# A change to a kernel

A Trainium2 kernel in Tile. Each change is traced through the code before it is run; then its result is given, and at the end why.

## The inputs

From the reference program:

~~~python
D_MODEL = 1024
BATCH = 1
SEQ = 512
DEPTH = 4
N_MIXERS = 4
EPS = 1e-6
CONV_WIDTH = 1024
CONV_K = 3
FOX_HEADS = 8
FOX_HEAD_DIM = 128
FOX_WIDTH = FOX_HEADS * FOX_HEAD_DIM
Q_BLOCK = 128
GDN_HEADS = 8
GDN_HEAD_DIM = 128
GDN_WIDTH = GDN_HEADS * GDN_HEAD_DIM
GDN_CONV_K = 4
GDN_CHUNK = 64
SWA_HEADS = 16
SWA_KV_HEADS = 4
SWA_GROUP = SWA_HEADS // SWA_KV_HEADS
SWA_HEAD_DIM = 64
SWA_WIDTH = SWA_HEADS * SWA_HEAD_DIM
SWA_KV_WIDTH = SWA_KV_HEADS * SWA_HEAD_DIM
WINDOW = 128
ROPE_THETA = 10000.0
N_CONV_LAYERS = (DEPTH + 3) // 4
N_FOX_LAYERS = (DEPTH + 2) // 4
N_GDN_LAYERS = (DEPTH + 1) // 4
N_SWA_LAYERS = DEPTH // 4
DEPTH_2 = 1
N_MEM = 256
SB_HEADS = 8
SB_HEAD_DIM = 64
SB_WIDTH = SB_HEADS * SB_HEAD_DIM
ML_HEADS = 4
ML_HEAD_DIM = 128
ML_WIDTH = ML_HEADS * ML_HEAD_DIM
ML_CONV = 4
ML_CHUNK = 128
XA_HEADS = 4
XA_HEAD_DIM = 128
XA_WIDTH = XA_HEADS * XA_HEAD_DIM
N_BRANCH = 3
D_FF = 2816
FF_CONV = 3
IN_TOTAL = sum(IN_SIZES)
_drawn_inputs = setup_inputs
def setup_inputs(seed=0):
    out = dict(first_inputs(seed))
    for name, value in second_inputs(seed + 1).items():
        if name != "x":
            out[name + "_2"] = value
    return out
def setup_inputs(seed=0):
    import zlib
    import numpy as np
    out = dict(_drawn_inputs(seed))
    spreads = {}
    factors = {'swa_sinks': 8.0,
     'g_mix_2': 4.313,
     'ml_conv_b_2': 64.0,
     'ml_b_i_2': 200.0,
     'ml_g_out_2': 34.358,
     'g_mem_2': 8.0,
     'xa_g_q_2': 8.0,
     'xa_g_k_2': 8.0,
     'g_ffn_2': 13.55,
     'ff_conv_b_2': 27.482}
    for name, (base, spread) in spreads.items():
        noise = np.random.default_rng([zlib.crc32(name.encode()), seed]).standard_normal(out[name].shape)
        drawn = base * np.exp(spread * noise) if base else spread * noise
        out[name] = __import__('jax').numpy.asarray(drawn.astype(out[name].dtype))
    for name, factor in factors.items():
        out[name] = (out[name] * factor).astype(out[name].dtype)
    return out
~~~

## The kernel

This version passes the check below. Parts that the changes do not touch are left out, as marked.

~~~python
import math
from collections import OrderedDict
from contextlib import ExitStack, contextmanager
import numpy as np
import concourse.bass as bass
from concourse import mybir
F32 = mybir.dt.float32
F32R = mybir.dt.float32r
BF16 = mybir.dt.bfloat16
I32 = mybir.dt.int32
AF = mybir.ActivationFunctionType
ALU = mybir.AluOpType
AX = mybir.AxisListType
PSUM = bass.MemoryType.PSUM
DRAM = bass.MemoryType.DRAM
P = 128
S = 512
D = 1024
NK = 8
NT = 4
EPS = 1e-6
NEG = -1e30
NW = 3
def fm_units(w, order):
    kk, n = w.shape
    u = w.reshape(kk // P, P, n // P, P).transpose(2, 1, 0, 3)
    u = u.reshape(n // P, P, kk)
    return u[np.asarray(order)]
def tm_units(w):
    kk, n = w.shape
    u = w.reshape(kk // 256, 2, P, n // 512, 512).transpose(3, 0, 2, 1, 4)
    return u.reshape(-1, P, 1024)
def small_units(w):
    kk, n = w.shape
    return w.reshape(kk // P, P, n).transpose(1, 0, 2).reshape(P, -1)
def head_rows(v):
    v = np.asarray(v)
    return np.tile(v, P // v.shape[0]).reshape(P, 1)
def cols_of(v):
    return np.asarray(v).reshape(-1, P).T
def rep_of(v):
    v = np.asarray(v).reshape(1, -1)
    return np.broadcast_to(v, (P, v.shape[1]))
def pack(inp):
# ... lines 45 to 131 left out
    cons = {
        "c": OrderedDict(
            ident=np.eye(P),
            ones=np.ones((P, P)),
            freq=np.tile(inv, (P, 1)),
# ... lines 137 to 167 left out
class Stream:
    def __init__(self, kb, look=NW - 1):
        self.kb, self.look = kb, look
        self.plan, self.ready, self.pos, self.done = [], [], 0, 0
        self.slot, self.unit = 0, None
    def add(self, src, n, base=0):
        for i in range(n):
            self.plan.append(src if n == 1 else src[base + i])
    def fetch(self):
        kb, nc = self.kb, self.kb.nc
        i = self.done
        self.done += 1
        n = self.plan[i].shape[-1]
        raw = kb.wp.tile([P, 1024], F32, tag="raw", name=f"raw{i}", bufs=3)[:, :n]
        nc.sync.dma_start(raw, self.plan[i])
        hi = kb.wp.tile([P, 1024], F32R, tag="whi", name=f"whi{i}", bufs=NW)[:, :n]
        lo = kb.wp.tile([P, 1024], F32R, tag="wlo", name=f"wlo{i}", bufs=NW)[:, :n]
        nc.scalar.copy(hi, raw)
        nc.vector.tensor_sub(lo, raw, hi.bitcast(F32))
        self.ready.append((hi, lo))
    def tile(self):
        if self.slot % 8 == 0:
            self.unit = self.next()
        c = slice(self.slot % 8 * P, (self.slot % 8 + 1) * P)
        self.slot += 1
        return self.unit[0][:, c], self.unit[1][:, c]
    def next(self):
        while self.done < min(self.pos + 1 + self.look, len(self.plan)):
            self.fetch()
        r = self.ready[self.pos]
        self.ready[self.pos] = None
        self.pos += 1
        return r
class KB:
    def __init__(self, ctx, tc, aps, off, coff):
        self.ctx, self.tc, self.nc, self.aps = ctx, tc, tc.nc, aps
        self.off, self.coff = off, coff
        pool = lambda *a, **k: ctx.enter_context(tc.tile_pool(*a, **k))
# ... lines 206 to 212 left out
        self.stage = ("pa", 4)
        nc = self.nc
        a = aps["cols"]
        self.cols = self.cp.tile([P, a.shape[1]], F32, name="cols")
# ... lines 217 to 221 left out
        self.nhalf = self.cp.tile([P, 16], F32, name="nhalf")
# ... lines 223 to 225 left out
        self.identb = self.cp.tile([P, P], BF16, name="identb")
        nc.vector.tensor_copy(self.identb, self.ident)
    def load_cons(self, grp, pool):
        a = self.aps[grp]
        t = pool.tile([P, -(-a.shape[1] // 16) * 16], F32, name=f"cons_{grp}")[:, :a.shape[1]]
        self.nc.gpsimd.dma_start(t, a)
        self.cons[grp] = t
    def col(self, key, j=None):
        o, n = self.off[key]
        return self.cols[:, o:o + n] if j is None else self.cols[:, o + j:o + j + 1]
    def con(self, key):
        grp, o, n = self.coff[key]
        return self.cons[grp][:, o:o + n]
    def n(self, s):
        self.uid += 1
        return f"{s}{self.uid}"
    @contextmanager
    def scope(self, cons=None, banks=5):
        old = self.lp, self.sp, self.pa, self.stage
        with ExitStack() as c:
            self.stage = ("pa", banks)
            if banks:
                self.pa = c.enter_context(self.tc.tile_pool(name=self.n("pa"), bufs=banks, space=PSUM))
            self.lp = c.enter_context(self.tc.tile_pool(name=self.n("lp"), bufs=2))
            self.sp = c.enter_context(self.tc.tile_pool(name=self.n("sp"), bufs=4))
            if cons:
                self.load_cons(cons, self.lp)
            yield
        self.lp, self.sp, self.pa, self.stage = old
    def big(self, name, dt=F32, bufs=2, shape=None):
        shape = list(shape or [P, S])
        if len(shape) > 2 or shape[1] % 16 == 0:
            return self.lp.tile(shape, dt, tag=name, name=self.n(name), bufs=bufs)
        n = shape[1]
        return self.lp.tile([shape[0], -(-n // 16) * 16], dt, tag=name, name=self.n(name), bufs=bufs)[:, :n]
    def glob(self, name, dt=F32, bufs=1):
        return self.ap.tile([P, S], dt, tag=name, name=self.n(name), bufs=bufs)
    def small(self, shape, name, bufs=4, dt=F32):
        return self.sp.tile(shape, dt, tag=name, name=self.n(name), bufs=bufs)
    def acc(self, name="pj"):
        return self.pj.tile([P, S], F32, tag="pj", name=self.n(name))
    def att(self, name="pa"):
        tag, bufs = self.stage
        return self.pa.tile([P, S], F32, tag=tag, name=self.n(name), bufs=bufs)
    def mm3(self, out, a, b, start, stop):
        nc = self.nc
        (ah, al), (bh, bl) = a, b
        nc.tensor.matmul(out, ah, bh, start=start, stop=False)
        nc.tensor.matmul(out, ah, bl, start=False, stop=False)
        self.last = nc.tensor.matmul(out, al, bh, start=False, stop=stop)
    def split(self, src, name, scale=None, bufs=8, new=None):
        nc = self.nc
        new = new or self.big
        hi = new(name + "h", F32R, bufs)
        lo = new(name + "l", F32R, bufs)
        if scale is None:
            nc.scalar.copy(hi, src)
            nc.vector.tensor_sub(lo, src, hi.bitcast(F32))
        else:
            nc.scalar.activation(hi, src, AF.Copy, scale=scale)
            nc.vector.scalar_tensor_tensor(lo, src, scale, hi.bitcast(F32), ALU.mult, ALU.subtract)
        return hi, lo
    def fm(self, h, nk=NK):
        wh, wl = self.W.next()
        ps = self.acc()
        for k in range(nk):
            c = slice(k * P, (k + 1) * P)
            self.mm3(ps, (wh[:, c], wl[:, c]), h[k], k == 0, k == nk - 1)
        return ps
    def fm_tiles(self, h):
        ps = self.acc()
        for k in range(len(h)):
            self.mm3(ps, self.W.tile(), h[k], k == 0, k == len(h) - 1)
        return ps
# ... lines 300 to 312 left out
    def norm_begin(self):
        self.h, self.sq = [], None
    def norm_chunk(self, x, gain):
        nc = self.nc
        self.h.append(self.split(x, "h", gain, new=self.glob))
        if self.sq is None:
            self.sq = s = self.glob("sqa")
        else:
            s = self.glob("sq")
        nc.scalar.activation(s, x, AF.Square)
        if s is self.sq:
            pass
        else:
            nc.vector.tensor_add(self.sq, self.sq, s)
    def rstd_col(self, sq, n, scale=None, nt=NT):
# ... lines 328 to 331 left out
        m = self.gs.tile([P, NT], F32, tag="ms", name=self.n("ms"))
# ... lines 333 to 338 left out
        rc = self.gs.tile([P, 16], F32, tag="rcol", name=self.n("rcol"), bufs=3)[:, :NT]
        nc.gpsimd.tensor_tensor(rc[:, :nt], m[:, :nt], self.nhalf[:, :nt], ALU.pow)
        return rc
    def col_bcast(self, rc, name):
        nc = self.nc
        dg = self.glob("sq")
        for t in range(NT):
            nc.vector.tensor_scalar_mul(dg[:, t * P:(t + 1) * P], self.ident, rc[:, t:t + 1])
        ps = self.att("bc")
        nc.tensor.matmul(ps, self.ones, dg, start=True, stop=True)
        b = self.glob(name)
        nc.scalar.copy(b, ps)
        return b
    def norm_end(self):
        self.rc = self.rstd_col(self.sq, D)
        self.rb = self.col_bcast(self.rc, "rb")
    def silu_z(self, bufs=3):
        nc = self.nc
        zps = self.fm(self.h)
        z = self.big("z", bufs=bufs)
        nc.vector.tensor_mul(z, zps, self.rb)
        nc.scalar.activation(z, z, AF.Silu)
        return z
    def silu_z_tanh(self, bufs=3):
        nc = self.nc
        zps = self.fm(self.h)
        z = self.big("z", bufs=bufs)
        nc.vector.scalar_tensor_tensor(z, zps, 0.5, self.rb, ALU.mult, ALU.mult)
        t = self.big("zt", bufs=2)
        nc.scalar.activation(t, z, AF.Tanh)
        nc.vector.scalar_tensor_tensor(z, t, 1.0, z, ALU.add, ALU.mult)
        return z
    def gate(self, y, z, col=None):
        nc = self.nc
        gg = self.big("gg", bufs=1)
        if col is None:
            nc.vector.tensor_mul(gg, y, z)
        else:
            nc.vector.scalar_tensor_tensor(gg, y, col, z, ALU.mult, ALU.mult)
        return self.split(gg, "g")
    def load_x(self, k):
        x = self.glob("x", bufs=3)
        self.nc.sync.dma_start(x, self.x[k])
        return x
    def out_proj(self, g, gain, scale=None):
        nc = self.nc
        self.norm_begin()
        new = [None] * NK
        for m in range(NK):
            x = self.load_x(m)
            if scale is not None:
                nc.vector.scalar_tensor_tensor(x, x, self.col("nwf", m), scale, ALU.mult, ALU.mult)
            ps = self.fm_tiles(g)
            nc.vector.tensor_add(x, ps, x)
            if gain is None:
                nc.sync.dma_start(self.aps["out"][m], x)
                continue
            new[m] = self.dp.tile([P, S], F32, name=self.n("xd"), tag="xd", bufs=16)
            nc.sync.dma_start(new[m], x)
            if gain == "nwf":
                self.norm_chunk_final(x, m)
            else:
                self.norm_chunk(x, self.col(gain, m))
        self.x = new
# ... lines 403 to 429 left out
    def bcast_rows(self, rows, n, name):
        nc = self.nc
        d = self.dp.tile([n, S], F32, name=self.n(name))
        nc.gpsimd.dma_start(d, rows)
        def get(r, bufs=2):
            b = self.big(name, bufs=bufs)
            nc.sync.dma_start(b, d[r:r + 1, :].to_broadcast([P, S]))
            return b
        return get
    def small_fm(self, n, h):
        hi, lo = self.W.next()
        ps = self.acc()
        for k in range(NK):
            c = slice(k * n, (k + 1) * n)
            self.mm3(ps[:n, :], (hi[:, c], lo[:, c]), h[k], k == 0, k == NK - 1)
        return ps
    def fox_layer(self):
# ... lines 447 to 449 left out
        H = 8
# ... lines 451 to 454 left out
        v = [[None] * NT for _ in range(2)]
        def values(half):
            ps = self.tm(h)
            for t in range(NT):
                v[half][t] = self.big("v", bufs=8)
                nc.scalar.activation(v[half][t], ps[t], AF.Copy, scale=rc[:, t:t + 1])
# ... lines 461 to 517 left out
    def neg_log_sigmoid(self, x, n):
        nc = self.nc
        a = self.big("la", bufs=1)
        nc.scalar.activation(a[:n], x[:n], AF.Abs)
        nc.scalar.preload_act_table_set("natural_log_exp_and_others")
        nc.scalar.activation(a[:n], a[:n], AF.Exp, scale=-1.0)
        nc.scalar.activation(a[:n], a[:n], AF.Ln, bias=1.0)
        nc.vector.tensor_scalar_min(x[:n], x[:n], 0.0)
        nc.vector.tensor_sub(a[:n], a[:n], x[:n])
        return a
    def conv_taps(self, u, key, j, n, name="y", bias=None, bufs=2):
        nc = self.nc
        y = self.big(name, bufs=bufs)
        if bias is None:
            nc.vector.tensor_scalar_mul(y, u[:, 0:S], self.col(f"{key}0", j))
        else:
            nc.vector.tensor_scalar(y, u[:, 0:S], self.col(f"{key}0", j), bias, ALU.mult, ALU.add)
        for t in range(1, n):
            nc.vector.scalar_tensor_tensor(y, u[:, t:t + S], self.col(f"{key}{t}", j), y, ALU.mult, ALU.add)
        return y
    def t4(self, src, name, dst=None):
        ps = self.att(name)
        for t in range(NT):
            c = slice(t * P, (t + 1) * P)
            self.nc.tensor.transpose(ps[:, c], src[:, c], self.ident)
        return ps
    def sumsq4(self, ps, name, tmp="sqs"):
        nc = self.nc
        s = self.big(tmp, bufs=1)
        nc.scalar.activation(s, ps, AF.Square)
        r = self.small([P, NT], name)
        nc.vector.tensor_reduce(r, s.rearrange("p (t d) -> p t d", t=NT), AX.X, ALU.add)
        return r
    def rsqrt_small(self, r, scale, eps, name, n=NT):
        nc = self.nc
        m = self.small([P, n], name + "m")
        nc.vector.tensor_scalar(m, r, scale, eps, ALU.mult, ALU.add)
        o = self.small([P, n], name)
        nc.gpsimd.tensor_tensor(o, m, self.nhalf[:, :n], ALU.pow)
        return o
    def gdn_layer(self):
        nc = self.nc
        self.stage = ("pa", 2)
        self.norm_end()
        h, rb, rc = self.h, self.rb, self.rc
        H = 8
        self.stage = ("pa", 2)
# ... lines 565 to 571 left out
        A = slice(32, 40)
# ... lines 573 to 607 left out
        def conv_silu(i, hd):
            ps = self.fm(h)
            u = us[(3 * hd + i) % 2]
            nc.vector.tensor_mul(u[:, 3:], ps, rb)
            y = self.conv_taps(u, "gw", i * 8 + hd, 4, f"y{i}", bufs=3)
            nc.scalar.activation(y, y, AF.Silu)
            return y, u[:, 3:]
        late = []
        def finish():
            on, z = late.pop()
            old, self.stage = self.stage, ("pc", 1)
            with self.tc.issue_after(self.last.ins):
                ot = self.t4(on, "ot")
            if z is not None:
                g.append(self.gate(ot, z, self.col("gon")))
            else:
                o = self.big("o", bufs=NZ)
                nc.scalar.activation(o, ot, AF.Copy, scale=self.col("gon"))
                os_.append(o)
            self.stage = old
        for hd in range(H):
            self.stage = ("pa", 2)
            G = Gb(hd, 2)
# ... lines 631 to 662 left out
            X = self.block_inverses(dc)
# ... lines 664 to 681 left out
            with self.tc.issue_after(self.last.ins):
                E = self.unit_inverse_T(dc, X)
# ... lines 684 to 725 left out
        self.stage = ("pa", 2)
# ... lines 727 to 729 left out
    def sumsq_fm(self, src, s):
        nc = self.nc
        nc.scalar.activation(s, src, AF.Square)
        ps = self.att("ss")
        for t in range(NT):
            nc.tensor.matmul(ps[:, t:t + 1], s[:, t * P:(t + 1) * P], self.ones[:, 0:1], start=True, stop=True)
        return ps[:, :NT]
    def block_inverses(self, N):
        nc = self.nc
        B = 16
# ... lines 740 to 744 left out
        half = self.con("half").rearrange("p (a b) -> p a b", a=2).unsqueeze(1).to_broadcast([P, NT, 2, B])
# ... lines 746 to 748 left out
        dd = self.dp.tile([P, NT * B], F32, name=self.n("dd"), tag="dd", bufs=2)
# ... lines 750 to 753 left out
        X = self.small([P, NT, B], "X", 2)
# ... lines 755 to 763 left out
    def unit_inverse_T(self, N, X):
# ... lines 765 to 768 left out
        for s in (16, 32, 64):
# ... lines 770 to 808 left out
            X = X2
        return X.rearrange("p t c -> p (t c)")
    def rope_tables(self):
        nc = self.nc
        with ExitStack() as c:
            tp = c.enter_context(self.tc.tile_pool(name="rope", bufs=1))
            pi = tp.tile([P, NT], I32, name="pos_i")
            nc.gpsimd.dma_start(pi, self.aps["pos"])
            pf = tp.tile([P, NT], F32, name="pos_f")
            nc.vector.tensor_copy(pf, pi)
            ang = tp.tile([P, NT, 32], F32, name="ang")
# ... lines 820 to 824 left out
            for name, quarter in (("sin", 0.0), ("cos", 0.25)):
                k = tp.tile([P, NT, 32], F32, name=f"k_{name}")
                r = self.cp.tile([P, NT, 32], F32, name=f"rope_{name}")
# ... lines 828 to 833 left out
                if quarter:
                    nc.vector.tensor_scalar_add(r, r, math.pi / 2)
                nc.vector.tensor_scalar(r, r, 3.1415925, -3.1415925, ALU.min, ALU.max)
                nc.scalar.activation(r, r, AF.Sin)
                setattr(self, "rope_" + name, r)
    def swa_layer(self):
        nc = self.nc
        self.stage = ("s", 3)
        self.norm_end()
        h, rb, rc = self.h, self.rb, self.rc
# ... lines 844 to 850 left out
        def rope(ps, t, n, outs):
            p3 = ps.rearrange("p (n d) -> p n d", n=n)
            a, b = self.big("ra", F32, 1, [P, n, 64]), self.big("rb", F32, 1, [P, n, 64])
            bc = lambda v: v.unsqueeze(1).to_broadcast([P, n, v.shape[1]])
            nc.vector.tensor_mul(a, p3, bc(cr[:, t]))
            nc.vector.tensor_mul(b[:, :, :32], p3[:, :, 32:], bc(sr[:, t, :32]))
            nc.vector.tensor_mul(b[:, :, 32:], p3[:, :, :32], bc(sr[:, t, 32:]))
            for o in outs:
                nc.vector.tensor_add(o, a, b)
# ... lines 860 to 869 left out
        for g in range(4):
# ... lines 871 to 873 left out
            k = self.big("kT", bufs=4)
            nc.scalar.copy(k, ps)
            kT.append(k)
        for half in range(2):
            ps = self.tm(h)
            qt = []
# ... lines 880 to 883 left out
            for j in range(4):
# ... lines 885 to 889 left out
                qT.append(q)
        band = self.con("band")
        sink = self.col("sink")
        g = []
        for p in range(8):
# ... lines 895 to 898 left out
            for n in range(NT):
                lo = P if n == 0 else 0
                self.stage = ("s", 3)
                ps = self.att("s")
                sb = self.big("s", bufs=8, shape=[P, 2, 256])
                for j in range(2):
                    r = slice(64 * j, 64 * j + 64)
                    o = ps[:, 256 * j + lo:256 * j + 256]
                    nc.tensor.matmul(o, q[r, n * P:(n + 1) * P], k[r, (n - 1) * P + lo:(n + 1) * P], start=True, stop=True)
                    nc.vector.tensor_tensor_reduce(sb[:, j, lo:], o, band[:, lo:], 1.0, -3e38, ALU.add, ALU.max, mx[:, n, j:j + 1])
                sx.append(sb)
            sk = sink[:, 2 * p:2 * p + 2].unsqueeze(1).to_broadcast([P, NT, 2])
            nm, es = self.small([P, NT, 2], "nm", 2), self.small([P, NT, 2], "es", 2)
            nc.vector.tensor_tensor(mx, mx, sk, ALU.max)
            nc.vector.tensor_sub(es, sk, mx)
            nc.vector.tensor_scalar_mul(nm, mx, -1.0)
            nc.scalar.activation(es, es, AF.Exp)
            for n in range(NT):
                lo = P if n == 0 else 0
                for j in range(2):
                    nc.scalar.activation(sx[n][:, j, lo:], sx[n][:, j, lo:], AF.Exp, bias=nm[:, n, j:j + 1], accum_out=sm[:, n, j:j + 1])
            nc.vector.tensor_add(sm, sm, es)
            ri = self.small([P, NT, 2], "ri", 2)
            nc.vector.reciprocal(ri, sm)
            self.stage = ("o", 1)
            ops = self.att("o")
            for n in range(NT):
                lo = P if n == 0 else 0
                nc.vector.tensor_mul(sx[n][:, :, lo:], sx[n][:, :, lo:], ri[:, n].unsqueeze(2).to_broadcast([P, 2, 256 - lo]))
            for m in range(NT):
                ne = min(2, NT - m)
                self.stage = ("pt", 1)
                ps = self.att("pt")
                for j in range(2):
                    for e in range(ne):
                        c = slice((2 * j + e) * P, (2 * j + e + 1) * P)
                        nc.tensor.transpose(ps[:, c], sx[m + e][:, j, (1 - e) * P:(2 - e) * P], self.ident)
                pt = self.big("pt", bufs=4, shape=[P, 2, 2, P])
                nc.scalar.copy(pt[:, :, :ne], ps.rearrange("p (j e q) -> p j e q", j=2, e=2)[:, :, :ne])
                for j in range(2):
                    nc.tensor.matmul(ops[64 * j:64 * j + 64, m * P:(m + ne) * P], vt[m][:, kv * 64:kv * 64 + 64], pt[:, j, :ne].rearrange("p e q -> p (e q)"),
                                     start=m == 0, stop=True, skip_group_check=True)
            g.append(self.gate(ops, z))
        self.mem_split(self.mp)
        self.out_proj(g, "nwf")
    def norm_chunk_final(self, x, m):
        nc = self.nc
        if m == 0:
            self.gg = self.cp.tile([P, 32], F32, name="gg_mix")[:, :NK]
# ... lines 948 to 951 left out
        nc.scalar.activation(s, x, AF.Square, scale=self.col("nwf", m))
# ... lines 953 to 957 left out
    def norm_end_final(self):
        nc = self.nc
        r1 = self.rstd_col(self.sq, D)
        r2 = self.rstd_col(self.sq2, D, r1)
        rc = self.gs.tile([P, 16], F32, tag="rcol", name=self.n("rcol"), bufs=3)[:, :NT]
        nc.vector.tensor_mul(rc, r1, r2)
        self.rc = rc
        self.rb = self.col_bcast(rc, "rb")
        self.rb1 = self.col_bcast(r1, "sqb")
    def mem_split(self, pool):
        nc = self.nc
        hi, lo = pool.tile([P, NK, 256], F32R, name="mem_hi"), pool.tile([P, NK, 256], F32R, name="mem_lo")
        self.mem_sq = ss = pool.tile([P, 256], F32, name="mem_sq")
        self.mem = [(hi[:, k], lo[:, k]) for k in range(NK)]
        for j in range(0, NK, 2):
            raw = self.glob("x", bufs=3)
# ... lines 974 to 976 left out
            for i in range(2):
                r, q, c = raw[:, i * 256:(i + 1) * 256], sq[:, i * 256:(i + 1) * 256], self.col("gmem", j + i)
                nc.scalar.activation(hi[:, j + i], r, AF.Copy, scale=c)
                nc.vector.scalar_tensor_tensor(lo[:, j + i], r, c, hi[:, j + i].bitcast(F32), ALU.mult, ALU.subtract)
                if j + i:
                    nc.vector.tensor_add(ss, ss, q)
                else:
                    nc.vector.tensor_copy(ss, q)
    def xa_memory(self):
        nc = self.nc
        self.kTm = self.big("kTm", F32, 1, [P, 4, 256])
        self.vm = [self.big("vm") for _ in range(2)]
        with self.scope(banks=2):
            h = self.mem
            rm = self.rstd_col(self.mem_sq, D, nt=2)
# ... lines 992 to 994 left out
            for t in range(2):
# ... lines 996 to 1002 left out
                for j in range(4):
                    c = slice(j * P, (j + 1) * P)
                    nc.scalar.activation(kn[:, c], ps[t][:, c], AF.Copy, scale=rk[:, j:j + 1])
                kt = self.t4(kn, "kt")
# ... lines 1007 to 1010 left out
    def xa_heads(self):
        nc = self.nc
        out = []
        with self.scope():
            for hd in range(4):
# ... lines 1016 to 1019 left out
                nc.scalar.activation(sq, q, AF.Square)
                self.stage = ("m", 1)
                ms = self.att("ms")
                for t in range(NT):
                    nc.tensor.matmul(ms[:, t:t + 1], sq[:, t * P:(t + 1) * P], self.ones[:, 0:1], start=True, stop=True)
                rq = self.rsqrt_small(ms[:, :NT], 1.0 / P, EPS, "rq")
                nc.vector.tensor_scalar_mul(rq, rq, 1.0 / math.sqrt(P))
                mx, sm = self.small([P, NT], "mx", 2), self.small([P, NT], "sm", 2)
                self.stage = ("s", 3)
                ss = []
                for a in range(2):
                    s = self.att("s")
                    for t in (2 * a, 2 * a + 1):
                        nc.tensor.matmul(s[:, (t % 2) * 256:(t % 2 + 1) * 256], q[:, t * P:(t + 1) * P], self.kTm[:, hd], start=True, stop=True)
                    nc.vector.tensor_reduce(mx[:, 2 * a:2 * a + 2], s.rearrange("p (t m) -> p t m", t=2), AX.X, ALU.max)
                    ss.append(s)
                nb = self.small([P, NT], "nb", 2)
                nc.vector.scalar_tensor_tensor(nb, mx, -1.0, rq, ALU.mult, ALU.mult)
                pr = self.big("p", F32, 2, [P, NT, 256])
                for t in range(NT):
                    nc.scalar.activation(pr[:, t], ss[t // 2][:, (t % 2) * 256:(t % 2 + 1) * 256], AF.Exp, bias=nb[:, t:t + 1], scale=rq[:, t:t + 1], accum_out=sm[:, t:t + 1])
                ri = self.small([P, NT], "ri", 2)
                nc.vector.reciprocal(ri, sm)
                for t in range(NT):
                    nc.vector.tensor_scalar_mul(pr[:, t], pr[:, t], ri[:, t:t + 1])
                self.stage = ("pt", 1)
                pts = []
                for mb in range(2):
# ... lines 1048 to 1050 left out
                    pt = self.big(f"pt{mb}")
                    nc.scalar.copy(pt, ps)
                    pts.append(pt)
                self.stage = ("m", 1)
                o = self.att("o")
                for mb in range(2):
                    nc.tensor.matmul(o, self.vm[mb][:, hd * P:(hd + 1) * P], pts[mb], start=mb == 0, stop=mb == 1)
                y = self.yp.tile([P, S], F32, tag="y", name=self.n("y"), bufs=12)
                nc.scalar.copy(y, o)
                out.append(y)
        return out
    def ml_heads(self):
# ... lines 1063 to 1065 left out
        H = 4
        with self.scope():
            self.stage = ("s", 3)
            ps = self.small_fm(36, h)
            A, F = slice(0, 4), slice(32, 36)
# ... lines 1071 to 1074 left out
            la = self.big("y1")
            nc.scalar.activation(la[F], xr[F], AF.Abs)
            nc.scalar.preload_act_table_set("natural_log_exp_and_others")
            nc.scalar.activation(la[F], la[F], AF.Exp, scale=-1.0)
            nc.scalar.activation(la[F], la[F], AF.Ln, bias=1.0)
            nc.vector.tensor_scalar_min(xr[F], xr[F], 0.0)
            nc.vector.tensor_sub(la[F], la[F], xr[F])
            nB = self.big("nB", bufs=1, shape=[4, S])
            nc.vector.tensor_tensor_scan(nB, self.ones[F, 0:1].to_broadcast([4, S]), la[F], 0.0, ALU.mult, ALU.add)
            rows = self.big("rows", bufs=1, shape=[36, S])
            nc.gpsimd.memset(rows, 0.0)
            nc.vector.tensor_add(rows[A], xr[A], nB)
            M = self.big("M", bufs=1, shape=[4, S])
            zero = self.small([P, 1], "zero", 1)
            nc.gpsimd.memset(zero, 0.0)
            nc.vector.tensor_tensor_scan(M, rows[A], zero[A].to_broadcast([4, S]), 0.0, ALU.max, ALU.max)
            nc.vector.tensor_sub(rows[F], nB, M)
            nc.vector.tensor_scalar_mul(M, M, -1.0)
# ... lines 1093 to 1098 left out
            guard = self.small([P, NT, 4], "guard", 1)
            nc.scalar.activation(guard, gc[:, :, 32:36], AF.Exp)
            gcol = self.small([P, 4], "gcol", 1)
            nc.vector.tensor_scalar_mul(gcol, self.col("mlg"), 0.5)
            causT = self.con("causT4").unsqueeze(1).to_broadcast([P, NT, P])
            v4 = lambda a: a.rearrange("p (t d) -> p t d", t=NT)
            v = []
# ... lines 1106 to 1114 left out
            for hd in range(H):
# ... lines 1116 to 1135 left out
                for b in range(NT):
                    w = S - b * P
                    dd = self.big(f"D{b}", shape=[P, w])
                    a = gc[:, b, hd:hd + 1]
                    nc.scalar.activation(dd[:, :P], nMd[:, b * P:(b + 1) * P], AF.Exp, bias=a)
                    if w > P:
                        nc.scalar.activation(dd[:, P:], nM[:, (b + 1) * P:], AF.Exp, bias=a)
                    self.stage = ("s", 3)
                    ps = self.att("s")
                    nc.tensor.matmul(ps[:, :w], k[:, b * P:(b + 1) * P], q[:, b * P:], start=True, stop=True)
                    nc.vector.scalar_tensor_tensor(dd, ps[:, :w], 0.25 / math.sqrt(128), dd, ALU.mult, ALU.mult)
                    ws.append(dd)
                hn = self.big("hn", bufs=1)
                for a in range(2):
                    self.stage = ("n", 1)
                    ps = self.att("num")
                    p3 = ps[:, :258].rearrange("p (t d) -> p t d", t=2)
# ... lines 1153 to 1155 left out
                    den = self.small([P, 2], "den", 2)
                    nc.scalar.activation(den, p3[:, :, 128], AF.Abs)
                    nc.vector.tensor_tensor(den, den, guard[:, 2 * a:2 * a + 2, hd], ALU.max)
                    rd = self.small([P, 2], "rd", 2)
                    nc.vector.reciprocal(rd, den)
                    ss = self.small([P, 2], "ss", 2)
                    jk = self.big("jk", F32, 1, [P, P])
                    for t in range(2):
                        nc.scalar.activation(jk, p3[:, t, :128], AF.Square, accum_out=ss[:, t:t + 1])
                    nc.vector.tensor_mul(ss, ss, rd)
                    nc.vector.tensor_mul(ss, ss, rd)
                    r = self.rsqrt_small(ss, 1.0 / P, EPS, "rn", 2)
                    nc.vector.tensor_mul(r, r, rd)
                    for t in range(2):
                        nc.scalar.activation(hn[:, (2 * a + t) * P:(2 * a + t + 1) * P], p3[:, t, :128], AF.Copy, scale=r[:, t:t + 1])
                self.stage = ("ht", 1)
                ht = self.t4(hn, "ht")
                nc.vector.tensor_scalar(og, og, 1.0, gcol[:, hd:hd + 1], ALU.add, ALU.mult)
                y = self.yp.tile([P, S], F32, tag="y", name=self.n("y"), bufs=12)
                nc.vector.tensor_mul(y, ht, og)
                out.append(y)
        return out
    def sb_heads(self):
        nc = self.nc
        h, rb, rc = self.h, self.rb, self.rc
        out = []
        with self.scope():
            self.stage = ("z", 4)
            maskb = self.big("maskb", BF16, 1, [P, P])
            nc.vector.tensor_copy(maskb, self.con("striT4"))
            ntri, nones = self.big("ntri", F32R, 1, [P, P]), self.big("nones", F32R, 1, [P, P])
            nc.vector.tensor_copy(ntri, self.con("ntri4"))
            nc.vector.tensor_scalar_mul(nones, self.ones, -1.0)
            rbq = self.big("rbq", bufs=1)
            nc.vector.tensor_scalar_mul(rbq, rb, 0.125)
            v = []
            ps = self.tm(h)
            for t in range(NT):
                a = self.big("v", bufs=4)
                nc.scalar.activation(a, ps[t], AF.Copy, scale=rc[:, t:t + 1])
                v.append(a)
            for p in range(4):
                qps, kps = self.fm(h), self.fm(h)
                q, k = self.big("q"), self.big("k")
                nc.vector.tensor_mul(q, qps, rbq)
                nc.vector.tensor_mul(k, kps, rb)
                qs, ks = self.split(q, "q", bufs=1), self.split(k, "k", bufs=1)
                self.stage = ("o", 1)
                ops = self.att("o")
                sps = [[None] * NT for _ in range(2)]
                for b in reversed(range(NT)):
                    w = S - b * P
                    wts = []
                    for j in range(2):
                        r = slice(64 * j, 64 * j + 64)
                        self.stage = ("z", 4)
                        z = self.att("z")
                        if b < 3:
                            self.mm3(z[:, :w], [x[r, b * P:(b + 1) * P] for x in ks], [x[r, b * P:] for x in qs], True, True)
                        else:
                            nc.tensor.matmul(z[:, :w], k[r, b * P:(b + 1) * P], q[r, b * P:], start=True, stop=True)
                        e = self.big("e", bufs=4, shape=[P, w])
                        first = nc.scalar.activation(e, z[:, :w], AF.Abs)
                        if b == NT - 1:
                            with self.tc.issue_after(first.ins):
                                nc.scalar.preload_act_table_set("natural_log_exp_and_others")
                        nc.scalar.activation(e, e, AF.Exp, scale=-1.0)
                        nc.scalar.activation(e, e, AF.Ln, bias=1.0)
                        nc.vector.scalar_tensor_tensor(e, z[:, :w], 0.0, e, ALU.max, ALU.add)
                        nc.vector.tensor_mul(e[:, :P], e[:, :P], self.con("stri014"))
                        hi, lo = self.big(f"sh{b}", F32R, 2, [P, w]), self.big(f"sl{b}", F32R, 2, [P, w])
                        nc.scalar.copy(hi, e)
                        nc.vector.tensor_sub(lo, e, hi.bitcast(F32))
                        sps[j][b] = (hi, lo)
                        for c in reversed(range(b, NT)):
                            u = ntri if c == b else nones
                            for part in sps[j][c]:
                                nc.tensor.matmul(z[:, (c - b) * P:w], u, part, start=False, stop=True, skip_group_check=True)
                        nc.tensor.matmul(z[:, :P], self.identb, maskb, start=False, stop=True, skip_group_check=True)
                        wt = self.big(f"w{b}", shape=[P, w])
                        nc.scalar.activation(wt, z[:, :w], AF.Exp)
                        wts.append(wt)
                    for j in range(2):
                        c = slice(p * P + 64 * j, p * P + 64 * j + 64)
                        nc.tensor.matmul(ops[64 * j:64 * j + 64, b * P:], v[b][:, c], wts[j], start=b == NT - 1, stop=True, skip_group_check=True)
                y = self.yp.tile([P, S], F32, tag="y", name=self.n("y"), bufs=12)
                nc.scalar.copy(y, ops)
                out.append(y)
        return out
    def mix_layer(self):
        nc = self.nc
        with self.scope("c4", banks=0):
            self.yp = self.lp
            self.xa_memory()
            with self.scope(banks=1):
                self.norm_end_final()
            ys = [None] * 3
            ys[2] = self.xa_heads()
            ys[1] = self.ml_heads()
            ys[0] = self.sb_heads()
            with self.scope(banks=0):
                ysp = [[self.split(y, f"y{i}", bufs=4) for y in yy] for i, yy in enumerate(ys)]
                mg = []
                for m in range(0, NK, 2):
                    gt = []
                    for j in range(2):
                        for b in range(3):
                            ps = self.fm(self.h)
                            t = self.big("gt", bufs=6)
                            nc.vector.tensor_mul(t, ps, self.rb)
                            nc.scalar.activation(t, t, AF.Tanh, scale=0.5)
                            gt.append(t)
                    acc = [self.yp.tile([P, S], F32, tag="y", name=self.n("acc"), bufs=12) for _ in range(2)]
                    for b in range(3):
                        for j in range(2):
                            ps = self.fm_tiles(ysp[b])
                            t = gt[3 * j + b]
                            if b == 0:
                                nc.vector.scalar_tensor_tensor(acc[j], t, 1.0, ps, ALU.add, ALU.mult)
                            else:
                                nc.vector.scalar_tensor_tensor(t, t, 1.0, ps, ALU.add, ALU.mult)
                                nc.gpsimd.tensor_add(acc[j], acc[j], t)
                    mg += acc
            with self.scope(banks=0):
                self.out_proj([self.split(a, "mg", 0.5) for a in mg], "gffn", self.rb1)
    def ffn_layer(self):
        nc = self.nc
        self.norm_end()
        us = [self.big(f"u{i}", F32, 1, [P, S + 2]) for i in range(3)]
        for u in us:
            nc.gpsimd.memset(u[:, 0:2], 0.0)
        g = []
        n = 0
        for j in range(22):
            ys = []
            for i in range(2):
                ps = self.fm(self.h)
                u = us[n % 3]
                n += 1
                nc.vector.tensor_mul(u[:, 2:], ps, self.rb)
                y = self.conv_taps(u, "ffw", i * 22 + j, 3, f"y{i}", self.col("ffb", i * 22 + j))
                ys.append(y)
            nc.scalar.activation(ys[1], ys[1], AF.Silu)
            nc.vector.tensor_mul(ys[0], ys[0], ys[1])
            def at(name, dt, bufs, n=j % 16):
                if name[-1] == "l":
                    return self.big(name, dt, bufs)
                return self.big(name, dt, bufs, [P, S + 16])[:, n:n + S]
            g.append(self.split(ys[0], "g", bufs=22, new=at))
        self.out_proj(g, None)
def build(tc, aps, off, coff, layers=range(6)):
    with ExitStack() as ctx:
        kb = KB(ctx, tc, aps, off, coff)
        nc = tc.nc
        W = kb.W
        plan = [[("w0", 0, 40)], [("w1", 0, 4), ("w1f", 0, 1), ("w1", 4, 36)], [("w2f", 0, 1), ("w2", 0, 40)], [("w3", 0, 28)],
                [("w4m", 0, 8), ("w4", 0, 4), ("w4f", 0, 1), ("w4", 4, 28), ("w5", 0, 44)], [("w6", 0, 66)]]
        for i, units in enumerate(plan):
            if i in layers:
                for n, at, k in units:
                    W.add(aps[n], k, at)
        kb.x = [aps["xT"][k] for k in range(NK)]
        kb.norm_begin()
        for k in range(NK):
            if k in (0, 2, 4):
                W.fetch()
            x = kb.load_x(k)
            if layers[0] == 4:
                kb.norm_chunk_final(x, k)
            else:
                kb.norm_chunk(x, kb.col(f"nw{layers[0]}" if layers[0] < 4 else "gffn", k))
        fns = [kb.conv_layer, kb.fox_layer, kb.gdn_layer, kb.swa_layer]
        for i in range(4):
            if i in layers:
                if i == 3:
                    kb.mp = ctx.enter_context(tc.tile_pool(name="mp", bufs=1))
                with kb.scope(f"c{i}" if i else None):
                    fns[i]()
            if i == 0:
                kb.rope_tables()
        if 4 in layers:
            if 3 not in layers:
                kb.mp = ctx.enter_context(tc.tile_pool(name="mp", bufs=1))
                kb.mem_split(kb.mp)
            kb.mix_layer()
        if 5 in layers:
            with kb.scope():
                kb.ffn_layer()
        else:
            for k in range(NK):
                nc.sync.dma_start(aps["out"][k], kb.x[k])
def kernel(**inputs):
# ... lines 1348 to 1350 left out
    arrays, off, coff = pack(inputs)
    nc = _bacc.Bacc("TRN2", target_bir_lowering=False, num_devices=1)
    aps = {}
    for k, v in arrays.items():
        aps[k] = nc.dram_tensor(f"in_{k}_dram", v.shape, mybir.dt.from_np(v.dtype), kind="ExternalInput").ap()
    aps["out"] = nc.dram_tensor("out_0_dram", (NK, P, S), F32, kind="ExternalOutput").ap()
    with _tile.TileContext(nc) as tc:
        build(tc, aps, off, coff)
    r = _run(nc, [{f"in_{k}_dram": v for k, v in arrays.items()}], core_ids=[0])
# ... lines 1360 to 1362 left out
~~~

## The check

Each version is built for the chip and then run in the instruction-level simulator with its race detector on. The run must end, and the outputs must be finite and agree with the reference within bounds. A version can fail by a data race, a semaphore race, a deadlock, NaN or inf, wrong values, a read of memory that it has not written, or a refusal by the build. The simulator fills memory that was never written with NaN and refuses most reads of bytes that still belong to an earlier tile. Tile gives a tile its slot at its first write; tiles of one tag take their slots in the order in which the code first writes them, while other ready work may be reordered; a deadlock over slots is found when the kernel is built.

## Change 1, to the kernel above

~~~diff
--- before.py
+++ after.py
@@ -1200,44 +1200,45 @@
                 nc.vector.tensor_mul(q, qps, rbq)
                 nc.vector.tensor_mul(k, kps, rb)
                 qs, ks = self.split(q, "q", bufs=1), self.split(k, "k", bufs=1)
-                self.stage = ("o", 1)
-                ops = self.att("o")
-                sps = [[None] * NT for _ in range(2)]
+                ops = self.pa.tile([P, S], F32, tag="o", name=self.n("o"), bufs=1)
+                sps = [None] * NT
                 for b in reversed(range(NT)):
                     w = S - b * P
-                    wts = []
+                    z2 = self.pa.tile([P, 2, S], F32, tag="z", name=self.n("z"), bufs=2)
+                    z = z2[:, :, :w]
+                    half = [slice(0, 64), slice(64, 128)]
+                    if b < 3:
+                        passes = ((0, 0), (0, 1), (1, 0))
+                        for i, (x, y) in enumerate(passes):
+                            for j, r in enumerate(half):
+                                nc.tensor.matmul(z[:, j], ks[x][r, b * P:(b + 1) * P], qs[y][r, b * P:], start=i == 0, stop=i == 2)
+                    else:
+                        for j, r in enumerate(half):
+                            nc.tensor.matmul(z[:, j], k[r, b * P:(b + 1) * P], q[r, b * P:], start=True, stop=True)
+                    e = self.big("e", bufs=2, shape=[P, 2, w])
+                    first = nc.scalar.activation(e, z, AF.Abs)
+                    if b == NT - 1:
+                        with self.tc.issue_after(first.ins):
+                            nc.scalar.preload_act_table_set("natural_log_exp_and_others")
+                    nc.scalar.activation(e, e, AF.Exp, scale=-1.0)
+                    nc.scalar.activation(e, e, AF.Ln, bias=1.0)
+                    nc.vector.scalar_tensor_tensor(e, z, 0.0, e, ALU.max, ALU.add)
+                    nc.vector.tensor_mul(e[:, :, :P], e[:, :, :P], self.con("stri014").unsqueeze(1).to_broadcast([P, 2, P]))
+                    hi, lo = self.big(f"sh{b}", F32R, 1, [P, 2, w]), self.big(f"sl{b}", F32R, 1, [P, 2, w])
+                    nc.scalar.copy(hi, e)
+                    nc.vector.tensor_sub(lo, e, hi.bitcast(F32))
+                    sps[b] = (hi, lo)
                     for j in range(2):
-                        r = slice(64 * j, 64 * j + 64)
-                        self.stage = ("z", 4)
-                        z = self.att("z")
-                        if b < 3:
-                            self.mm3(z[:, :w], [x[r, b * P:(b + 1) * P] for x in ks], [x[r, b * P:] for x in qs], True, True)
-                        else:
-                            nc.tensor.matmul(z[:, :w], k[r, b * P:(b + 1) * P], q[r, b * P:], start=True, stop=True)
-                        e = self.big("e", bufs=4, shape=[P, w])
-                        first = nc.scalar.activation(e, z[:, :w], AF.Abs)
-                        if b == NT - 1:
-                            with self.tc.issue_after(first.ins):
-                                nc.scalar.preload_act_table_set("natural_log_exp_and_others")
-                        nc.scalar.activation(e, e, AF.Exp, scale=-1.0)
-                        nc.scalar.activation(e, e, AF.Ln, bias=1.0)
-                        nc.vector.scalar_tensor_tensor(e, z[:, :w], 0.0, e, ALU.max, ALU.add)
-                        nc.vector.tensor_mul(e[:, :P], e[:, :P], self.con("stri014"))
-                        hi, lo = self.big(f"sh{b}", F32R, 2, [P, w]), self.big(f"sl{b}", F32R, 2, [P, w])
-                        nc.scalar.copy(hi, e)
-                        nc.vector.tensor_sub(lo, e, hi.bitcast(F32))
-                        sps[j][b] = (hi, lo)
+                        nc.tensor.matmul(z[:, j, :P], self.identb, maskb, start=False, stop=True, skip_group_check=True)
                         for c in reversed(range(b, NT)):
                             u = ntri if c == b else nones
-                            for part in sps[j][c]:
-                                nc.tensor.matmul(z[:, (c - b) * P:w], u, part, start=False, stop=True, skip_group_check=True)
-                        nc.tensor.matmul(z[:, :P], self.identb, maskb, start=False, stop=True, skip_group_check=True)
-                        wt = self.big(f"w{b}", shape=[P, w])
-                        nc.scalar.activation(wt, z[:, :w], AF.Exp)
-                        wts.append(wt)
-                    for j in range(2):
+                            for part in sps[c]:
+                                nc.tensor.matmul(z[:, j, (c - b) * P:], u, part[:, j], start=False, stop=True, skip_group_check=True)
+                    wt = self.big(f"w{b}", bufs=1, shape=[P, 2, w])
+                    nc.scalar.activation(wt, z, AF.Exp)
+                    for j, r in enumerate(half):
                         c = slice(p * P + 64 * j, p * P + 64 * j + 64)
-                        nc.tensor.matmul(ops[64 * j:64 * j + 64, b * P:], v[b][:, c], wts[j], start=b == NT - 1, stop=True, skip_group_check=True)
+                        nc.tensor.matmul(ops[r, b * P:], v[b][:, c], wt[:, j], start=b == NT - 1, stop=True, skip_group_check=True)
                 y = self.yp.tile([P, S], F32, tag="y", name=self.n("y"), bufs=12)
                 nc.scalar.copy(y, ops)
                 out.append(y)
@@ -1297,11 +1298,7 @@
                 ys.append(y)
             nc.scalar.activation(ys[1], ys[1], AF.Silu)
             nc.vector.tensor_mul(ys[0], ys[0], ys[1])
-            def at(name, dt, bufs, n=j % 16):
-                if name[-1] == "l":
-                    return self.big(name, dt, bufs)
-                return self.big(name, dt, bufs, [P, S + 16])[:, n:n + S]
-            g.append(self.split(ys[0], "g", bufs=22, new=at))
+            g.append(self.split(ys[0], "g", bufs=22))
         self.out_proj(g, None)
 def build(tc, aps, off, coff, layers=range(6)):
     with ExitStack() as ctx:
~~~

### Trace

1. The diff, in order.
   - `ops` is now allocated directly: tag "o", bufs=1, one bank.
   - `sps` becomes one list indexed by b instead of two.
   - `z` becomes `z2`, `[P, 2, S]` F32, tag "z", bufs=2, sliced to `z2[:, :, :w]`.
   - The score matmuls run pass by pass, with j innermost.
   - `e` is `[P, 2, w]` with bufs=2. `sh{b}`, `sl{b}` and `w{b}` are `[P, 2, w]` with bufs=1.
   - The mask matmul moves ahead of the triangular matmuls.
   - The PV matmuls read `wt[:, j]`.
   - In `ffn_layer` the staggered `at` is removed, so `gh` becomes `[P, S]`, bufs=22.

2. Score matmul shapes. For b=3, w=128: `z[:, j]` is 128 columns, from k at 384:512 and q at 384:512. For b=2, w=256: stationary 256:384, moving 256:512. For b=0, w=512: stationary 0:128, moving 0:512. Row j of `z2` starts at j*512*4 = 2048 bytes, so j=0 and j=1 sit in separate 2 KiB banks, and no matmul crosses a bank.

3. Do the interleaved groups erase each other? The order is (i=0,j=0), (i=0,j=1), (i=1,j=0) and so on. `start=i == 0` clears a bank's written bits; the Trainium skill's PSUM page gives that region as one 2 KiB bank times the quadrants written. The j=1 start clears only the second bank, and each bank then gets two accumulating passes. The pairs (0,0), (0,1), (1,0) are hi·hi, hi·lo and lo·hi, the products of `mm3`. This closes.

4. Row tiles. j=0 contracts over partitions 0:64 and j=1 over 64:128. These are different row tiles, but their outputs lie in different banks, so the two-row-tiles-in-one-bank hazard does not arise between them.

5. Readers of `z`. `nc.scalar.activation(e, z, AF.Abs)` reads both banks with a strided pattern, at most 1024 elements per partition, and PSUM is legal for ScalarE. `scalar_tensor_tensor(e, z, 0.0, e, ...)` has one PSUM tensor and one SBUF tensor, which VectorE accepts. Abs, Exp and Ln fill all 2*w elements of `e` before `hi` and `lo` are formed. The mask product broadcasts `stri014` over j with shape `[P, 2, P]`, matching `e[:, :, :P]`.

6. Triangular sums. At b=3, c=3: output `z[:, j, 0:]` is 128 wide, and `part[:, j]` is 128. At b=1, c=2: output starts at 128 of w=384, so 256 columns, and `sps[2]` has w=256. At b=0, c=3: output starts at 384, 128 columns, matching `sps[3]`. Going down in b, each `sps[c]` is filled before use. `sps[b]` is a (hi, lo) tuple, so `part[:, j]` is the correct half.

7. Does moving the mask matter? It adds to z after Abs and the max have been taken from z; Tile tracks these accesses and waits. The later sums are added on top of the mask. Unmasked entries receive the mask's contribution in either order, and Exp reads z only after all of them. No missing term appears, though the mask constants are in left-out lines of `pack`.

8. Lifetimes. `sh3`/`sl3` have one slot and live through b=0 of one p. The next p first writes them after the last triangular matmuls, which do not depend on that next write. `w{b}` is released by its two PV matmuls. `e` is released after `tensor_sub`. No cycle is found here.

9. SBUF. `e` goes from 4*w*4 bytes to 2*2*w*4, at most 8 KiB either way. `sh`, `sl` and `w` go from two slots of w to one slot of 2*w, unchanged. In the FFN, `gh` shrinks by 22*64 bytes. The `at` removal writes and reads the same `[P, S]` values, so it closes.

10. PV. `ops[r, b * P:]` takes `v[b][:, c]` (64 columns) and `wt[:, j]` (w columns). The start at b=3 clears its half's two quadrants of the bank; later b values first overwrite new columns and accumulate in old ones. The halves j use different quadrants. This closes.

11. PSUM slots. Before the changed loop, unchanged lines say `self.stage = ("z", 4)` and then `ps = self.tm(h)`. Does that call also make tag "z" tiles in this same `self.pa`? `tm` is left out. Its caller reads `ps[t]` for four t, and `tm_units` stores each unit as two K blocks by 512 columns, so one pass over the streamed units accumulates four `[P, 512]` outputs, four banks.

12. Can the `pj` pool supply all four? `xa_heads` uses "m" 1, "s" 3 and "pt" 1, five banks of `pa`, while `pj` stays open. Of eight banks at most three are left to `pj`. So at least one of the four outputs appears to come from `att`, which uses `tag, bufs = self.stage`: tag "z", bufs=4, one bank. The stage line placed just before the call fits this.

13. Tag "z" in one pool is then requested with bufs=4 at 2 KiB and with bufs=2 at 4 KiB. Slots of a tag share the largest size. Four slots of two banks need 8 banks; adding "o" gives 9 before any `pj` bank, against 8 in total. Under the bufs=2 reading alone the sum is 4 + 1, which fits with three for `pj`. How conflicting counts are merged is not printed, but keeping four slots cannot fit, and the passing sum was 4 + 1.

14. Weighing. The arithmetic of the rewritten loop closes: separate banks per half, matching widths, equal SBUF space. The outstanding fault is the shared "z" tag, with the old stage of 4 still in force for the value projection and slots now twice as large. It would be met at pool allocation, before any instruction runs. The forecast is a build refusal for lack of PSUM space, with uncertainty because `tm` and the count merge are unseen.

Verdict before the run: the build refuses it (chance of passing: 36 in 100).

### Result

The version was refused by the build.

~~~text
AssertionError: In a pool, same tags must have the same bufs, align_bytes and offset, but bufs 2 != 4 or align_bytes 32 != 32 or offset None != None for z
  line 1355, in kernel: build(tc, aps, off, coff)
  line 1337, in build: kb.mix_layer()
  line 1256, in mix_layer: ys[0] = self.sb_heads()
  line 1207, in sb_heads: z2 = self.pa.tile([P, 2, S], F32, tag="z", name=self.n("z"), bufs=2)
~~~

## Trying a fix

Step 13 names the clash: `z2` asks tag "z" for the message's 2 buffers, while the likely source of the 4 is `tm(h)` under `self.stage = ("z", 4)`. Separate, successive PSUM pools satisfy both without assuming how many tiles the hidden `tm` needs.

~~~diff
--- before.py
+++ after.py
@@ -1180,6 +1180,7 @@
         h, rb, rc = self.h, self.rb, self.rc
         out = []
-        with self.scope():
-            self.stage = ("z", 4)
+        with ExitStack() as own:
+            own.enter_context(self.scope(banks=0))
+            lp = self.lp
             maskb = self.big("maskb", BF16, 1, [P, P])
             nc.vector.tensor_copy(maskb, self.con("striT4"))
@@ -1190,9 +1191,12 @@
             nc.vector.tensor_scalar_mul(rbq, rb, 0.125)
             v = []
-            ps = self.tm(h)
-            for t in range(NT):
-                a = self.big("v", bufs=4)
-                nc.scalar.activation(a, ps[t], AF.Copy, scale=rc[:, t:t + 1])
-                v.append(a)
+            with self.scope():
+                self.stage = ("z", 4)
+                ps = self.tm(h)
+                for t in range(NT):
+                    a = lp.tile([P, S], F32, tag="v", name=self.n("v"), bufs=4)
+                    nc.scalar.activation(a, ps[t], AF.Copy, scale=rc[:, t:t + 1])
+                    v.append(a)
+            own.enter_context(self.scope())
             for p in range(4):
                 qps, kps = self.fm(h), self.fm(h)
~~~

The value projection keeps its old four-buffer setting in a pool that closes before the paired pool opens. The latter needs 4 + 1 banks, and the values stay in the outer SBUF pool, as `yp` tiles do. SBUF requests are otherwise unchanged. The risks are the pool handover and a hidden fault in the two-bank views or the reordered mask; neither shows in the printed arithmetic, so a pass is likely. Chance of passing: 80 in 100.

The patched version passed the check.

The run confirms that the rewritten loop and the patch together pass in the simulator; the patched version was not run on a chip. That `tm(h)` asks for tag "z" was a guess at left-out lines, marked likely, and the pass agrees with it. The patch cures the fault and keeps the whole change. The `ffn_layer` hunk was not tested alone.

## Why change 1 failed

The deciding rule comes from the message: within one pool, all tiles of one tag must be given the same `bufs`. Before the change, the loop's `self.att("z")` took its count from `self.stage`, which the loop set again to `("z", 4)`, the value in force before `tm(h)`, so the requests agreed. The direct `self.pa.tile` call for `z2` bypasses that setting.

On a chip. The build refuses this version, so no program exists and nothing reaches a chip.

The trace in hindsight. The cause is reached in part: steps 11 to 13 find the tag clash but predict refusal for space. Step 14's "a build refusal for lack of PSUM space" is false: the build stops earlier, on unequal counts. Its "at pool allocation" is false too: the refusal came at the `z2` tile call. Step 13's "the passing sum was 4 + 1" is right. Steps 11 and 12 rested on the left-out `tm`; the result supports their inference that a "z" tile with 4 already existed. Step 13's doubt about merging counts is settled: unequal counts are refused.

To carry over. When a change gives a tag a new `bufs`, look for every other request of that tag in the same pool, including those made through a stage setting left in force before a helper call.
